# A change to a kernel

A Trainium2 kernel in Tile for eight cores. Each change is traced through the code before it is run; then its result is given, and at the end why.

## The inputs

From the reference program:

~~~python
D_MODEL = 1024
BATCH = 1
SEQ = 1024
DEPTH = 1
HEAD_DIM = 64
GRID_W = 64
NA_HEADS = 8
NA_KH_MAX = 8
NA_KW = 16
NA_QCB = NA_KW
NA_SPAN = 2 * NA_KW
SW_HEADS = 8
SW_KV_HEADS = 2
SW_WINDOW = 128
SW_BLOCK = 128
T5_BUCKETS = 32
T5_MAX_DIST = 128
FFN_HIDDEN = -(-8 * D_MODEL // (3 * 256)) * 256
A_W = NA_HEADS * HEAD_DIM
B_QW = SW_HEADS * HEAD_DIM
B_KVW = SW_KV_HEADS * HEAD_DIM
IN_WIDTHS = [A_W, A_W, A_W, B_QW, B_KVW, B_KVW, D_MODEL, D_MODEL]
IN_WIDTH = sum(IN_WIDTHS)
IN_SPLITS = list(np.cumsum(IN_WIDTHS)[:-1])
RMS_EPS = 1e-6
NEG_INF = -1e30
kernel_name = "hybrid_natten_swa_gated_encoder_block"
_drawn_inputs = setup_float32
def setup_float32(seed: int = 0) -> dict:
    key = jax.random.key(0)
    ks = jax.random.split(key, 18)
    f32 = jnp.float32
    def w(k, shape, fan_in):
        return jax.random.normal(k, shape, f32) * fan_in ** -0.5
    def gain(k, shape):
        return 1.0 + 0.05 * jax.random.normal(k, shape, f32)
    return {
        "x": jax.random.normal(ks[0], (BATCH, SEQ, D_MODEL), f32),
        "norm_mix": gain(ks[1], (DEPTH, D_MODEL)),
        "w_in": w(ks[2], (DEPTH, D_MODEL, IN_WIDTH), D_MODEL),
        "q_norm_a": gain(ks[3], (DEPTH, HEAD_DIM)),
        "k_norm_a": gain(ks[4], (DEPTH, HEAD_DIM)),
        "rpb_a": 0.1 * jax.random.normal(ks[5], (DEPTH, 2 * NA_KH_MAX - 1, 2 * NA_KW - 1, NA_HEADS), f32),
        "q_norm_b": gain(ks[6], (DEPTH, HEAD_DIM)),
        "k_norm_b": gain(ks[7], (DEPTH, HEAD_DIM)),
        "sink_b": 1.0 + 0.5 * jax.random.normal(ks[8], (DEPTH, SW_HEADS), f32),
        "t5_table": 0.1 * jax.random.normal(ks[9], (T5_BUCKETS, SW_HEADS), f32),
        "w_branch_a": w(ks[10], (DEPTH, A_W, D_MODEL), A_W),
        "w_branch_b": w(ks[11], (DEPTH, B_QW, D_MODEL), B_QW),
        "w_out": w(ks[12], (DEPTH, D_MODEL, D_MODEL), D_MODEL),
        "norm_ffn": gain(ks[13], (DEPTH, D_MODEL)),
        "w_gate": w(ks[14], (DEPTH, D_MODEL, FFN_HIDDEN), D_MODEL),
        "w_up": w(ks[15], (DEPTH, D_MODEL, FFN_HIDDEN), D_MODEL),
        "w_down": w(ks[16], (DEPTH, FFN_HIDDEN, D_MODEL), FFN_HIDDEN),
    }
def setup_float32(seed=0):
    import zlib
    import numpy as np
    out = dict(_drawn_inputs(seed))
    spreads = {}
    factors = {'norm_mix': 5.489,
     'q_norm_a': 8.0,
     'k_norm_a': 8.0,
     'rpb_a': 6.878,
     'q_norm_b': 8.0,
     'k_norm_b': 8.0,
     'sink_b': 8.0,
     't5_table': 8.0,
     'norm_ffn': 6.508}
    for name, (base, spread) in spreads.items():
        noise = np.random.default_rng([zlib.crc32(name.encode()), seed]).standard_normal(out[name].shape)
        drawn = base * np.exp(spread * noise) if base else spread * noise
        out[name] = __import__('jax').numpy.asarray(drawn.astype(out[name].dtype))
    for name, factor in factors.items():
        out[name] = (out[name] * factor).astype(out[name].dtype)
    return out
def setup_inputs():
    return {k: jnp.asarray(v).astype(jnp.bfloat16) for k, v in setup_float32(0).items()}
~~~

## The kernel

This version passes the check below.

~~~python
import numpy as np
import ml_dtypes
import concourse.bass as bass
from concourse import mybir
BF = mybir.dt.bfloat16
F16 = mybir.dt.float16
F32 = mybir.dt.float32
AF = mybir.ActivationFunctionType
ALU = mybir.AluOpType
AX = mybir.AxisListType
ALL = ("core_a", "core_b", "hbm")
GROUPS = [list(range(8))]
NEG = -1e30
EPS = 1e-6
SPAN = [0, 8, 24, 32]
TYPE = [0, 1, 1, 2]
NRING = 24
def input_shard_spec():
    return {
        "x": (None, ALL, None),
        "rpb_a": (None, None, None, ALL),
        "sink_b": (None, ALL),
        "t5_table": (None, ALL),
    }
def _t5_onehot():
    rel = np.arange(-128, 129)
    half, max_exact = 16, 8
    ret = (rel > 0).astype(np.int32) * half
    n = np.abs(rel)
    large = max_exact + (np.log(np.maximum(n, 1) / max_exact) / np.log(128 / max_exact) * (half - max_exact)).astype(np.int32)
    large = np.minimum(large, half - 1)
    bucket = ret + np.where(n < max_exact, n, large)
    oh = np.zeros((33, 512), np.float32)
    oh[32] = NEG
    for i, b in enumerate(bucket):
        oh[b, 127 + i] = 1.0
        oh[32, 127 + i] = 0.0
    return oh.astype(ml_dtypes.bfloat16)
def kernel(tc, ins, outs):
    nc = tc.nc
    ET = mybir.EngineType
    pid = nc.partition_id()
    out = outs[0][0]
    x = ins["x"][0]
    w_in = ins["w_in"][0]
    c_onehot = nc.inline_tensor(_t5_onehot(), name="c_onehot")
    c_neg = nc.inline_tensor(np.full((16, 3 * 15 * 32), NEG, np.float32).astype(ml_dtypes.bfloat16), name="c_neg")
    c_ident = nc.inline_tensor(np.eye(128, dtype=np.float16), name="c_ident")
    sel_np = np.zeros((2, 64, 4, 2, 32), np.float32)
    for j in range(4):
        for r in range(2):
            for c in range(32):
                sel_np[r, SPAN[j] + c, j, r, c] = 1.0
    cb_np = np.concatenate([np.eye(128), np.eye(128)[::-1], sel_np.reshape(128, 256)], axis=1)
    c_b = nc.inline_tensor(cb_np.astype(ml_dtypes.bfloat16), name="c_b")
    rskew = nc.dram_tensor("rskew", [3, 16, 15, 32], BF)
    tbrow = nc.dram_tensor("tbrow", [1, 512], BF)
    with tc.sbuf_pool(name="const", bufs=1) as cp, \
         tc.sbuf_pool(name="work", bufs=2) as wp, \
         tc.sbuf_pool(name="ring", bufs=1) as rp, \
         tc.psum_pool(name="ps", bufs=1) as pp, \
         tc.manual_schedule(engines={ET.PE, ET.Activation, ET.DVE, ET.Pool, ET.SP}):
        def ps(tag, shape=(128, 512), dt=F32):
            return pp.tile(list(shape), dt, tag=tag, bufs=2, name="ps_" + tag)
        def f32t():
            return wp.tile([128, 512], F32, tag="f4", bufs=4, name="f4")
        nc.scalar.preload_act_table_set("natural_log_exp_and_others")
        x_own = cp.tile([128, 1024], BF, name="x_own")
        nc.sync.dma_start(out=x_own[:], in_=x)
        wv = w_in.rearrange("(k p) c -> p k c", p=128)
        kv = pid // 4
        wq = [cp.tile([128, 8, 128], BF, name=f"wq{i}") for i in range(3)]
        for i, offs in enumerate(((pid * 64, pid * 64 + 1536), (pid * 64 + 512, kv * 64 + 2048), (kv * 64 + 2176, pid * 64 + 1024))):
            for h, off in enumerate(offs):
                nc.sync.dma_start(out=wq[i][:, :, h * 64:(h + 1) * 64], in_=wv[:, :, bass.ds(off, 64)])
        ident = cp.tile([128, 128], F16, name="ident")
        nc.scalar.dma_start(out=ident[:], in_=c_ident[:, :])
        g_rows = cp.tile([16, 128], BF, name="g_rows")
        nc.scalar.dma_start(out=g_rows[0:8], in_=ins["norm_mix"][0].rearrange("(k p) -> k p", p=128))
        nc.scalar.dma_start(out=g_rows[8:16], in_=ins["norm_ffn"][0].rearrange("(k p) -> k p", p=128))
        cb = cp.tile([128, 512], BF, name="cb")
        identb, flip, sel = cb[:, 0:128], cb[:, 128:256], cb[:, 256:512].rearrange("p (j c) -> p j c", j=4)
        onehot = cp.tile([33, 512], BF, name="onehot")
        t5 = cp.tile([33, 1], BF, name="t5")
        nc.scalar.dma_start(out=onehot[:], in_=c_onehot[:, :])
        gains = cp.tile([128, 2], BF, name="gains")
        sink = cp.tile([128, 1], BF, name="sink")
        hTo = [cp.tile([128, 2, 128], F16, name=f"hTo{h}") for h in range(4)]
        hT = [cp.tile([128, 8, 2, 128], F16, tag=f"big{h}", name=f"hT{h}") for h in range(4)]
        wgi = rp.tile([128, 8, 256], BF, tag="ring", bufs=NRING, name="wgi")
        with tc.collective(replica_groups=GROUPS, shared_outs=[h[:] for h in hT], sems=4) as cc:
            rt = ins["rpb_a"][0, 0:1, 0:1, 0:1]
            nc.gpsimd.dma_start(out=rskew.ap().rearrange("a b c d -> (a b c d)").rearrange("(p f) -> p f", p=16), in_=c_neg[:, :])
            nc.gpsimd.dma_start(out=t5[0:32], in_=ins["t5_table"][:, :])
            def src(off, ap):
                return bass.AP(tensor=rt.tensor, offset=rt.offset + off, ap=ap)
            def dst(off, ap):
                return bass.AP(tensor=rskew.ap().tensor, offset=off, ap=ap)
            TS = 16 * 480
            nc.gpsimd.dma_start(out=dst(TS, [[481, 16], [32, 15], [1, 16]]), in_=src(7, [[0, 16], [31, 15], [1, 16]]))
            nc.gpsimd.dma_start(out=dst(8 * 480, [[481, 8], [32, 15], [1, 16]]), in_=src(7, [[0, 8], [31, 15], [1, 16]]))
            nc.gpsimd.dma_start(out=dst(2 * TS + 8, [[481, 9], [32, 15], [1, 16]]), in_=src(7, [[0, 9], [31, 15], [1, 16]]))
            nc.gpsimd.dma_start(out=dst(0, [[32, 15], [480, 8], [1, 16]]), in_=src(15, [[31, 15], [-1, 8], [1, 16]]))
            nc.gpsimd.dma_start(out=dst(2 * TS + 9 * 480 + 16, [[32, 15], [480, 7], [1, 16]]), in_=src(6, [[31, 15], [-1, 7], [1, 16]]))
            warm = cp.tile([128, 512], BF, name="warm")
            nc.vector.memset(warm[:], 0.0)
            eps1 = cp.tile([128, 1], F32, name="eps1")
            nc.vector.memset(eps1[:], EPS)
            nc.vector.memset(t5[32:33], 1.0)
            blk64 = cp.tile([128, 128], BF, name="blk64")
            nc.vector.memset(blk64[:], 0.0)
            for h in range(2):
                nc.vector.memset(blk64[h * 64:(h + 1) * 64, h * 64:(h + 1) * 64], 1.0 / 64)
            ones = cp.tile([128, 128], BF, name="ones")
            nc.vector.memset(ones[:], 1.0 / 1024)
            bias_r = cp.tile([128, 2, 3, 384], BF, tag="br", name="bias_r")
            nc.vector.memset(bias_r[:], NEG)
            def warm_up(n):
                for _ in range(n):
                    w_ps = ps("s")
                    nc.tensor.matmul(w_ps[:], lhsT=warm[:, 0:128], rhs=warm[:], start=True, stop=True)
            ss = cp.tile([128, 2], F32, name="ss")
            junk = wp.tile([128, 1024], BF, tag="junk", bufs=1, name="junk")
            nc.scalar.activation(junk[:, 0:512], x_own[:, 0:512], AF.Square, accum_out=ss[:, 0:1])
            nc.vector.tensor_tensor_reduce(out=junk[:, 512:1024], in0=x_own[:, 512:1024], in1=x_own[:, 512:1024], scale=1.0, scalar=0.0,
                                           op0=ALU.mult, op1=ALU.add, accum_out=ss[:, 1:2])
            ssb = cp.tile([128, 1], F32, name="ssb")
            nc.vector.tensor_scalar(out=ssb[:], in0=ss[:, 1:2], scalar1=1.0 / 1024, scalar2=EPS, op0=ALU.mult, op1=ALU.add)
            rx = cp.tile([128, 1], F32, name="rx")
            nc.scalar.activation(rx[:], ss[:, 0:1], AF.Ln, bias=ssb[:], scale=1.0 / 1024)
            nc.scalar.activation(rx[:], rx[:], AF.Exp, scale=-0.5)
            ho = wp.tile([128, 1024], F16, tag="x", bufs=5, name="ho")
            warm_up(8)
            gt_ps = ps("tp", (128, 16), F16)
            g16 = cp.tile([16, 128], F16, name="g16")
            nc.vector.tensor_copy(g16[:], g_rows[:])
            nc.tensor.transpose(gt_ps[:], g16[:], ident[0:16, 0:16])
            gT = cp.tile([128, 16], F16, name="gT")
            nc.vector.tensor_copy(gT[:], gt_ps[:])
            g_mix, g_ffn = gT[:, 0:8], gT[:, 8:16]
            nc.vector.tensor_scalar(out=ho[:, 0:512], in0=x_own[:, 0:512], scalar1=rx[:], scalar2=None, op0=ALU.mult)
            nc.scalar.activation(ho[:, 512:1024], x_own[:, 512:1024], AF.Copy, scale=rx[:])
            sent = []
            for h in range(4):
                if h % 2 == 0:
                    tp = ps("tp", (128, 4, 128), F16)
                    for k in range(4):
                        nc.tensor.transpose(tp[:, k], ho[:, (2 * h + k) * 128:(2 * h + k + 1) * 128], ident[:])
                nc.vector.tensor_tensor(out=hTo[h][:], in0=tp[:, 2 * (h % 2):2 * (h % 2) + 2], in1=g_mix[:, 2 * h:2 * h + 2].unsqueeze(2).to_broadcast([128, 2, 128]), op=ALU.mult)
                d = hT[h][:].rearrange("p r k t -> p r (k t)")
                inc = cc.remote_dma_broadcast_einops(d, hTo[h][:].rearrange("p k t -> p (k t)"), remote_sem=cc.sems[h], repeat="R p f -> S p R f")
                sent.append((d, inc))
            tb_ps = ps("o")
            nc.tensor.matmul(tb_ps[0:1, :], lhsT=t5[:], rhs=onehot[:], start=True, stop=True)
            tb_sb = cp.tile([1, 512], BF, name="tb_sb")
            nc.scalar.copy(tb_sb[:], tb_ps[0:1, :])
            warm_up(5)
            for h, (d, inc) in enumerate(sent):
                cc.wait_inc(cc.sems[h], inc, acquire=[d])
        nc.gpsimd.dma_start(out=tbrow[:, :], in_=tb_sb[:])
        for i, (n, p0) in enumerate((("q_norm_a", 0), ("k_norm_a", 0), ("q_norm_b", 64), ("k_norm_b", 64))):
            nc.gpsimd.dma_start(out=gains[p0:p0 + 64, i % 2:i % 2 + 1], in_=ins[n][0].rearrange("(p o) -> p o", o=1))
        nc.gpsimd.dma_start(out=sink[:], in_=ins["sink_b"][0:1, 0:1].to_broadcast([128, 1]))
        nc.gpsimd.dma_start(out=cb[:], in_=c_b[:, :])
        for r in range(16):
            g, rs = r // 8, min(max(r - 4, 0), 8)
            c0 = (rs - 4 * g) * 32
            p0 = (r - 8 * g) * 16
            nc.sync.dma_start(out=bias_r[p0:p0 + 16, g, :, c0:c0 + 256],
                              in_=dst((rs - r + 7) * 32, [[480, 16], [TS, 3], [1, 256]]))
        bias_f = cp.tile([128, 384], BF, name="bias_f")
        nc.sync.dma_start(out=bias_f[:], in_=bass.AP(tensor=tbrow.ap().tensor, offset=0, ap=[[1, 128], [1, 384]]))
        bias_b = cp.tile([128, 384], BF, name="bias_b")
        gain = cp.tile([128, 1], F32, name="gain")
        nc.vector.scalar_tensor_tensor(out=gain[:], in0=gains[:, 0:1], scalar=-0.125, in1=gains[:, 1:2], op0=ALU.mult, op1=ALU.mult)
        nsink = cp.tile([128, 1], F32, name="nsink")
        nc.vector.tensor_scalar(out=nsink[:], in0=sink[:], scalar1=-1.0, scalar2=None, op0=ALU.mult)
        sb_mid = [cp.tile([128, 385], F32, name=f"sb_mid{i}") for i in range(3)]
        sb_end = [cp.tile([128, 257], F32, name=f"sb_end{i}") for i in range(2)]
        for s in sb_mid:
            nc.vector.tensor_copy(s[:, 384:385], nsink[:])
        for s in sb_end:
            nc.vector.tensor_copy(s[:, 256:257], nsink[:])
        def ring(shape, src_ap, name):
            t_ = rp.tile(shape, BF, tag="ring", bufs=NRING, name=name)
            nc.sync.dma_start(out=t_[:], in_=src_ap)
            return t_
        nc.sync.dma_start(out=wgi[:], in_=wv[:, :, bass.ds(pid * 256 + 2304, 256)])
        wab = []
        wba_v = ins["w_branch_a"][0].rearrange("(h d) n -> d h n", d=64)
        wbb_v = ins["w_branch_b"][0].rearrange("(h d) n -> d h n", d=64)
        for i in range(4):
            t_ = rp.tile([128, 2, 1024], BF, tag="ring", bufs=NRING, name="wab")
            nc.sync.dma_start(out=t_[0:64], in_=wba_v[:, 2 * i:2 * i + 2])
            nc.sync.dma_start(out=t_[64:128], in_=wbb_v[:, 2 * i:2 * i + 2])
            wab.append(t_)
        wo_v = ins["w_out"][0].rearrange("(k p) n -> p k n", p=128)
        wo = [ring([128, 2, 1024], wo_v[:, 2 * i:2 * i + 2], "wo") for i in range(4)]
        wg_v = ins["w_gate"][0].rearrange("(k p) n -> p k n", p=128)
        wu_v = ins["w_up"][0].rearrange("(k p) n -> p k n", p=128)
        wd_v = ins["w_down"][0].rearrange("(k p) n -> p k n", p=128)
        ffn_w = []
        for j in range(11):
            gt = ring([128, 8, 256], wg_v[:, :, j * 256:(j + 1) * 256], "gt")
            ut = ring([128, 8, 256], wu_v[:, :, j * 256:(j + 1) * 256], "ut")
            ffn_w.append((gt, ut))
        dn_w = []
        for hf in range(2):
            for i in range(0, 22, 4):
                n = min(4, 22 - i)
                dn_w.append(ring([128, n, 512], wd_v[:, i:i + n, hf * 512:(hf + 1) * 512], "dn"))
        qT = cp.tile([128, 1024], F16, name="qT")
        kT = cp.tile([128, 1024], F16, name="kT")
        qv = qT[0:64].rearrange("p (g j r c) -> p g j r c", g=2, j=4, r=8)
        kvw = kT[0:64].rearrange("p (r c) -> p r c", c=64)
        v_a = cp.tile([128, 4, 4, 64], BF, name="v_a")
        v_t = cp.tile([128, 8, 128], BF, name="v_t")
        pjs, rss, sqs = {}, {}, {}
        def mm_qk(h, i, ks=range(8)):
            if (h, i) not in pjs:
                pjs[h, i] = ps("o" if (h, i) == (1, 0) else "pj")
            for k in ks:
                nc.tensor.matmul(pjs[h, i][:], lhsT=wq[i][:, k], rhs=hT[k // 2][:, 4 * h:4 * h + 4, k % 2], start=(k == 0), stop=(k == 7))
        def sq_qk(h, i):
            sq = wp.tile([128, 512], BF, tag="sq", bufs=2, name="sq")
            nc.scalar.activation(sq[:], pjs[h, i][:], AF.Square)
            sqs[h, i] = sq
        def ms_qk(h, i):
            ms = ps("s")
            nc.tensor.matmul(ms[:], lhsT=blk64, rhs=sqs[h, i][:], start=True, stop=True)
            ln = f32t()
            nc.scalar.activation(ln[:], ms[:], AF.Ln, bias=eps1[:])
            rs = f32t()
            nc.scalar.activation(rs[:], ln[:], AF.Exp, scale=-0.5)
            rss[h, i] = rs
        def nm_qk(h, i):
            pj, rs = pjs[h, i], rss[h, i]
            if i:
                nc.vector.scalar_tensor_tensor(out=kT[:, h * 512:(h + 1) * 512], in0=pj[:], scalar=gain[:], in1=rs[:], op0=ALU.mult, op1=ALU.mult)
            else:
                nc.vector.tensor_tensor(out=qT[64:128, h * 512:(h + 1) * 512], in0=pj[64:128], in1=rs[64:128], op=ALU.mult)
        def nm_qa(h):
            pj, rs = pjs[h, 0], rss[h, 0]
            nc.vector.tensor_tensor(out=qv[:, h], in0=pj[0:64].rearrange("p (r j c) -> p j r c", r=8, j=4),
                                    in1=rs[0:64].rearrange("p (r j c) -> p j r c", r=8, j=4), op=ALU.mult)
        pvs = {}
        def mm_v(t):
            if t % 4 == 0:
                pvs[0] = ps("o", (128, 4, 128))
            for k in range(8):
                nc.tensor.matmul(pvs[0][:, t % 4], lhsT=hT[k // 2][:, t, k % 2], rhs=wq[2][:, k], start=(k == 0), stop=(k == 7))
            if t % 2:
                nc.scalar.copy(v_t[:, t - 1:t + 1], pvs[0][:, t % 4 - 1:t % 4 + 1])
        def mm_sel(G):
            pv = ps("tp")
            for j in range(4):
                for r2 in range(2):
                    nc.tensor.matmul(pv[r2 * 64:(r2 + 1) * 64, j * 64:(j + 1) * 64], lhsT=sel[:, j], rhs=v_t[:, 2 * G + r2, 64:128],
                                     start=True, stop=True)
            nc.scalar.copy(v_a[:, G], pv[:, 0:256].rearrange("p (j d) -> p j d", d=64))
        OT = cp.tile([128, 8, 128], BF, name="OT")
        OTf = OT[:].rearrange("p s t -> p (s t)")
        blk = {}
        def st_score(kind, n):
            s_ps = ps("s")
            if kind == "a":
                g, j = n // 4, n % 4
                nk = ne = 384
                nc.tensor.matmul(s_ps[:, 0:nk], lhsT=qT[0:64, n * 128:(n + 1) * 128],
                                 rhs=kvw[:, 4 * g:4 * g + nk // 32, SPAN[j]:SPAN[j] + 32], start=True, stop=True)
                s = wp.tile([128, 384], F32, tag="s", bufs=2, name="s")
                bias, init = bias_r[:, g, TYPE[j], 0:nk], 1e30
                vs = [v_a[:, g + c, j] for c in range(3)]
            else:
                lo, hi = max(0, n - 1), min(8, n + 2)
                nk = (hi - lo) * 128
                ne = nk + 1
                b0 = (lo - n + 1) * 128
                nc.tensor.matmul(s_ps[:, 0:nk], lhsT=qT[64:128, n * 128:(n + 1) * 128], rhs=kT[64:128, lo * 128:hi * 128], start=True, stop=True)
                s = sb_end[n // 7] if n in (0, 7) else sb_mid[n % 3]
                bias, init = bias_b[:, b0:b0 + nk], nsink[:]
                vs = [v_t[:, lo + c, 0:64] for c in range(hi - lo)]
            blk[kind, n] = (s_ps, s, bias, init, nk, ne, vs)
        def st_exp(kind, n):
            s_ps, s, bias, init, nk, ne, vs = blk[kind, n]
            m = wp.tile([128, 1], F32, tag="m", bufs=4, name="m")
            nc.vector.tensor_tensor_reduce(out=s[:, 0:nk], in0=s_ps[:, 0:nk], in1=bias, scale=1.0, scalar=init,
                                           op0=ALU.add, op1=ALU.min, accum_out=m[:])
            p = wp.tile([128, 385], F16, tag="p", bufs=2, name="p")
            sm = wp.tile([128, 1], F32, tag="sm", bufs=4, name="sm")
            nc.scalar.activation(p[:, 0:ne], s[:, 0:ne], AF.Exp, bias=m[:], scale=-1.0, accum_out=sm[:])
            blk[kind, n] = [p, nk, vs, sm]
        def st_rec(kind, n):
            sm = blk[kind, n][3]
            rs = wp.tile([128, 1], F32, tag="rs", bufs=4, name="rs")
            nc.vector.reciprocal(rs[:], sm[:])
            blk[kind, n][3] = rs
        def st_norm(kind, n):
            p, nk, vs, rs = blk[kind, n]
            pn = wp.tile([128, 384], F16, tag="pn", bufs=2, name="pn")
            nc.vector.tensor_scalar(out=pn[:, 0:nk], in0=p[:, 0:nk], scalar1=rs[:], scalar2=None, op0=ALU.mult)
            blk[kind, n] = [pn, nk, vs]
        def st_pt(kind, n):
            pn, nk, vs = blk[kind, n]
            tp = ps("tp", (128, 3, 128), F16)
            pT = wp.tile([128, 3, 128], F16, tag="pT", bufs=3, name="pT")
            w = nk // 128
            for c in range(w):
                nc.tensor.transpose(tp[:, c], pn[:, c * 128:(c + 1) * 128], ident[:])
            blk[kind, n] += [pT, tp]
        def st_ev(kind, n):
            pn, nk, vs, pT, tp = blk[kind, n]
            w = nk // 128
            if n % 2:
                nc.scalar.copy(pT[:, 0:w], tp[:, 0:w])
            else:
                nc.vector.tensor_copy(pT[:, 0:w], tp[:, 0:w])
        o_of = {}
        def st_o(kind, n):
            pn, nk, vs, pT, tp = blk[kind, n]
            h = n // 4
            if n % 4 == 0:
                o_of[kind] = ps("o")
            o = o_of[kind][0:64] if kind == "a" else o_of[kind][64:128]
            for c, v in enumerate(vs):
                nc.tensor.matmul(o[:, (n % 4) * 128:(n % 4 + 1) * 128], lhsT=v, rhs=pT[:, c], start=(c == 0), stop=(c == len(vs) - 1))
        def st_ot(kind, n):
            h = n // 4
            o = o_of[kind][0:64] if kind == "a" else o_of[kind][64:128]
            if n % 2:
                n0 = n % 4 - 1
                if kind == "a":
                    nc.vector.tensor_copy(OTf[0:64, h * 512:(h + 1) * 512].rearrange("p (r j c) -> p j r c", r=8, j=4)[:, n0:n0 + 2],
                                          o.rearrange("p (j r c) -> p j r c", j=4, r=8)[:, n0:n0 + 2])
                else:
                    nc.scalar.copy(OTf[64:128, (n - 1) * 128:(n + 1) * 128], o[:, n0 * 128:(n0 + 2) * 128])
        egs = [cp.tile([128, 8, 128], F16, name=f"egs{i}") for i in range(2)]
        eg = cp.tile([128, 2, 8, 128], F16, name="eg")
        gp_of = {}
        def st_gate(q):
            u, k = q // 8, q % 8
            i, h = u // 2, u % 2
            if k == 0:
                gp_of[0] = ps("pj")
            nc.tensor.matmul(gp_of[0][:], lhsT=wgi[:, k, i * 128:(i + 1) * 128], rhs=hT[k // 2][:, 4 * h:4 * h + 4, k % 2], start=(k == 0), stop=(k == 7))
            if k == 7:
                nc.scalar.activation(egs[i][:, 4 * h:4 * h + 4], gp_of[0][:].rearrange("p (s t) -> p s t", s=4), AF.Tanh, scale=0.5)
        def send_gate(i):
            d = eg[:, i]
            with tc.collective(replica_groups=GROUPS, shared_outs=[d], sems=1) as cc:
                inc = cc.remote_dma_broadcast_einops(d, egs[i][:], remote_sem=cc.sems[0], rearrange="R p S t -> S p R t")
                cc.wait_inc(cc.sems[0], inc, acquire=[d])
        for p in range(4):
            for h, i in ((0, 0), (0, 1), (1, 0)):
                mm_qk(h, i, (2 * p, 2 * p + 1))
        sq_qk(0, 0)
        sq_qk(0, 1)
        sq_qk(1, 0)
        mm_v(0)
        mm_v(1)
        ms_qk(0, 0)
        ms_qk(0, 1)
        nm_qk(0, 0)
        nm_qa(0)
        nm_qk(0, 1)
        mm_v(2)
        mm_v(3)
        bb_ps = ps("tp")
        nc.tensor.matmul(bb_ps[:, 0:384], lhsT=flip, rhs=bias_f[:], start=True, stop=True)
        nc.vector.tensor_scalar(out=bias_b[:], in0=bb_ps[:, 0:384], scalar1=-1.0, scalar2=None, op0=ALU.mult)
        ms_qk(1, 0)
        nm_qk(1, 0)
        nm_qa(1)
        mm_qk(1, 1)
        sq_qk(1, 1)
        order = [("b", i) for i in range(4)] + [("a", i) for i in range(4)] + [("b", i) for i in range(4, 8)] + [("a", i) for i in range(4, 8)]
        gq = [0]
        def fill(n):
            if n == 0:
                mm_v(4)
                ms_qk(1, 1)
                mm_v(5)
            elif n == 1:
                nm_qk(1, 1)
                for g in range(2):
                    nc.vector.tensor_scalar(out=bias_r[:, g], in0=bias_r[:, g], scalar1=-1.0, scalar2=None, op0=ALU.mult)
                mm_v(6)
            elif n == 2:
                mm_v(7)
                mm_sel(0)
            elif n == 3:
                for G in range(1, 4):
                    mm_sel(G)
            else:
                for _ in range(3):
                    if gq[0] < 32:
                        st_gate(gq[0])
                        gq[0] += 1
        st_score(*order[0])
        for n in range(18):
            if n < 16:
                st_exp(*order[n])
            if 0 <= n - 1 < 16:
                st_rec(*order[n - 1])
            if 0 <= n - 2 < 16:
                st_ev(*order[n - 2])
            if 0 <= n - 1 < 16:
                st_norm(*order[n - 1])
                st_pt(*order[n - 1])
            if n < 15:
                st_score(*order[n + 1])
            if 0 <= n - 3 < 16:
                st_ot(*order[n - 3])
            if 0 <= n - 2 < 16:
                st_o(*order[n - 2])
            fill(n)
            if n == 11:
                send_gate(0)
            if n == 15:
                send_gate(1)
        st_ot(*order[15])
        orecv = wp.tile([128, 8, 128], BF, tag="x", bufs=5, name="orecv")
        with tc.collective(replica_groups=GROUPS, shared_outs=[orecv[:]], sems=1) as cc:
            (recv,) = cc.sems
            inc = cc.remote_dma_broadcast_einops(orecv[:], OT[:], remote_sem=recv, rearrange="R p S t -> S p R t")
            cc.wait_inc(recv, inc, acquire=[orecv[:]])
        warm_up(5)
        nc.scalar.preload_act_table_set("natural_log_exp_and_others")
        yT = wp.tile([128, 8, 128], BF, tag="x", bufs=5, name="yT")
        f = lambda a: a.rearrange("p i t -> p (i t)")
        for hf in range(2):
            pa_ = ps("pj", (128, 4, 128))
            pb_ = ps("s", (128, 4, 128))
            for i in range(4):
                c = hf * 4 + (0, 2, 1, 3)[i]
                for r in range(8):
                    nc.tensor.matmul(pa_[:, i], lhsT=wab[r // 2][0:64, r % 2, c * 128:(c + 1) * 128], rhs=orecv[0:64, r], start=(r == 0), stop=(r == 7))
                    nc.tensor.matmul(pb_[:, i], lhsT=wab[r // 2][64:128, r % 2, c * 128:(c + 1) * 128], rhs=orecv[64:128, r], start=(r == 0), stop=(r == 7))
            ya, yb = f32t(), f32t()
            nc.vector.scalar_tensor_tensor(out=ya[:].rearrange("p (i t) -> p i t", i=2), in0=eg[:, :, 2 * hf:2 * hf + 2].rearrange("p i r t -> p i (r t)"), scalar=1.0, in1=pa_[:].rearrange("p (i r) t -> p i (r t)", i=2), op0=ALU.add, op1=ALU.mult)
            nc.vector.scalar_tensor_tensor(out=yb[:].rearrange("p (i t) -> p i t", i=2), in0=eg[:, :, 4 + 2 * hf:6 + 2 * hf].rearrange("p i r t -> p i (r t)"), scalar=1.0, in1=pb_[:].rearrange("p (i r) t -> p i (r t)", i=2), op0=ALU.add, op1=ALU.mult)
            nc.vector.tensor_tensor(out=f(yT[:, hf * 4:hf * 4 + 4]), in0=ya[:], in1=yb[:], op=ALU.add)
        x2 = cp.tile([128, 1024], F32, tag="br", name="x2")
        x2b = wp.tile([128, 1024], BF, tag="x", bufs=5, name="x2b")
        h2T = wp.tile([128, 8, 128], BF, tag="x", bufs=5, name="h2T")
        sqT = wp.tile([128, 8, 128], BF, tag="x", bufs=5, name="sqT")
        po = [ps("o") for _ in range(2)]
        for ks in (range(4), range(4, 8)):
            for hf in range(2):
                for k in ks:
                    nc.tensor.matmul(po[hf][:], lhsT=yT[:, k - k % 4 + (0, 2, 1, 3)[k % 4]], rhs=wo[k // 2][:, k % 2, hf * 512:(hf + 1) * 512], start=(k == 0), stop=(k == 7))
        def resid(o, hf):
            nc.vector.scalar_tensor_tensor(out=o[:, hf * 512:(hf + 1) * 512], in0=po[hf][:], scalar=0.5, in1=x_own[:, hf * 512:(hf + 1) * 512], op0=ALU.mult, op1=ALU.add)
        resid(x2b, 0)
        resid(x2b, 1)
        for hf in range(2):
            tp = ps("tp", (128, 4, 128), BF)
            for k in range(4):
                nc.tensor.transpose(tp[:, k], x2b[:, hf * 512 + k * 128:hf * 512 + (k + 1) * 128], identb)
            nc.vector.tensor_tensor(out=h2T[:, hf * 4:hf * 4 + 4], in0=tp[:], in1=g_ffn[:, hf * 4:hf * 4 + 4].unsqueeze(2).to_broadcast([128, 4, 128]), op=ALU.mult)
            nc.scalar.activation(sqT[:, hf * 4:hf * 4 + 4], tp[:], AF.Square)
        resid(x2, 0)
        resid(x2, 1)
        rB = cp.tile([128, 128], F32, name="rB")
        def row_scale():
            ms = ps("tp")
            for k in range(8):
                nc.tensor.matmul(ms[:, 0:128], lhsT=ones, rhs=sqT[:, k], start=(k == 0), stop=(k == 7))
            lnB = cp.tile([128, 128], F32, name="lnB")
            nc.scalar.activation(lnB[:], ms[:, 0:128], AF.Ln, bias=eps1[:])
            nc.scalar.activation(rB[:], lnB[:], AF.Exp, scale=-0.5)
            nc.scalar.preload_act_table(AF.Silu)
        us = cp.tile([128, 22, 128], BF, name="us")
        for j in range(11):
            pg = ps("pj" if j % 2 else "s", (128, 4, 128))
            for wi, wt in enumerate(ffn_w[j]):
                for i in range(2):
                    for k in range(8):
                        nc.tensor.matmul(pg[:, wi * 2 + i], lhsT=wt[:, k, i * 128:(i + 1) * 128], rhs=h2T[:, k], start=(k == 0), stop=(k == 7))
            if j == 0:
                row_scale()
            gu = f32t()
            g4 = gu[:].rearrange("p (i t) -> p i t", i=4)
            nc.vector.tensor_tensor(out=g4, in0=pg[:], in1=rB[:].unsqueeze(1).to_broadcast([128, 4, 128]), op=ALU.mult)
            sl = wp.tile([128, 2, 128], F32, tag="sl", bufs=2, name="sl")
            nc.scalar.activation(sl[:], g4[:, 0:2], AF.Silu)
            nc.vector.tensor_tensor(out=us[:, 2 * j:2 * j + 2], in0=g4[:, 2:4], in1=sl[:], op=ALU.mult)
        every = [cp.tile([128, 8, 256], BF, tag=f"big{i}", name="every") for i in range(4)]
        ov = out.rearrange("(r p) f -> p r f", p=128)
        with tc.collective(replica_groups=GROUPS, shared_outs=[e[:] for e in every], sems=4) as cc:
            incs = []
            for i in range(4):
                acc = ps("o" if i < 2 else "tp")
                w0, hf = i % 2 * 256, i // 2
                for k in range(22):
                    nc.tensor.matmul(acc[:, 0:256], lhsT=us[:, k], rhs=dn_w[hf * 6 + k // 4][:, k % 4, w0:w0 + 256], start=(k == 0), stop=(k == 21))
                res = cp.tile([128, 256], BF, name=f"res{i}")
                nc.vector.tensor_tensor(out=res[:], in0=acc[:, 0:256], in1=x2[:, i * 256:(i + 1) * 256], op=ALU.add)
                incs.append(cc.remote_dma_broadcast_einops(every[i][:], res[:], remote_sem=cc.sems[i], repeat="R p f -> S p R f"))
            for i in range(4):
                cc.wait_inc(cc.sems[i], incs[i], acquire=[every[i][:]])
        for i in range(4):
            nc.scalar.dma_start(out=ov[:, :, i * 256:(i + 1) * 256], in_=every[i][:])
~~~

## The check

Each version is built for the chip and then run in the instruction-level simulator with its race detector on. The run must end, and the outputs must be finite and agree with the reference within bounds. A version can fail by a data race, a semaphore race, a deadlock, NaN or inf, wrong values, a read of memory that it has not written, or a refusal by the build. The simulator fills memory that was never written with NaN and refuses most reads of bytes that still belong to an earlier tile. Tile gives a tile its slot at its first write; tiles of one tag take their slots in the order in which the code first writes them, while other ready work may be reordered; a deadlock over slots is found when the kernel is built.

## Change 1, to the kernel above

~~~diff
--- before.py
+++ after.py
@@ -65,12 +65,25 @@
         def f32t():
             return wp.tile([128, 512], F32, tag="f4", bufs=4, name="f4")
         nc.scalar.preload_act_table_set("natural_log_exp_and_others")
+        nc.scalar.dma_start(out=rskew.ap().rearrange("a b c d -> (a b c d)").rearrange("(p f) -> p f", p=16), in_=c_neg[:, :])
         x_own = cp.tile([128, 1024], BF, name="x_own")
         nc.sync.dma_start(out=x_own[:], in_=x)
         wv = w_in.rearrange("(k p) c -> p k c", p=128)
         kv = pid // 4
         wq = [cp.tile([128, 8, 128], BF, name=f"wq{i}") for i in range(3)]
         for i, offs in enumerate(((pid * 64, pid * 64 + 1536), (pid * 64 + 512, kv * 64 + 2048), (kv * 64 + 2176, pid * 64 + 1024))):
+            if i == 2:
+                rt = ins["rpb_a"][0, 0:1, 0:1, 0:1]
+                def src(off, ap):
+                    return bass.AP(tensor=rt.tensor, offset=rt.offset + off, ap=ap)
+                def dst(off, ap):
+                    return bass.AP(tensor=rskew.ap().tensor, offset=off, ap=ap)
+                TS = 16 * 480
+                nc.sync.dma_start(out=dst(TS, [[481, 16], [32, 15], [1, 16]]), in_=src(7, [[0, 16], [31, 15], [1, 16]]))
+                nc.sync.dma_start(out=dst(8 * 480, [[481, 8], [32, 15], [1, 16]]), in_=src(7, [[0, 8], [31, 15], [1, 16]]))
+                nc.sync.dma_start(out=dst(2 * TS + 8, [[481, 9], [32, 15], [1, 16]]), in_=src(7, [[0, 9], [31, 15], [1, 16]]))
+                nc.sync.dma_start(out=dst(0, [[32, 15], [480, 8], [1, 16]]), in_=src(15, [[31, 15], [-1, 8], [1, 16]]))
+                nc.sync.dma_start(out=dst(2 * TS + 9 * 480 + 16, [[32, 15], [480, 7], [1, 16]]), in_=src(6, [[31, 15], [-1, 7], [1, 16]]))
             for h, off in enumerate(offs):
                 nc.sync.dma_start(out=wq[i][:, :, h * 64:(h + 1) * 64], in_=wv[:, :, bass.ds(off, 64)])
         ident = cp.tile([128, 128], F16, name="ident")
@@ -89,19 +102,7 @@
         hT = [cp.tile([128, 8, 2, 128], F16, tag=f"big{h}", name=f"hT{h}") for h in range(4)]
         wgi = rp.tile([128, 8, 256], BF, tag="ring", bufs=NRING, name="wgi")
         with tc.collective(replica_groups=GROUPS, shared_outs=[h[:] for h in hT], sems=4) as cc:
-            rt = ins["rpb_a"][0, 0:1, 0:1, 0:1]
-            nc.gpsimd.dma_start(out=rskew.ap().rearrange("a b c d -> (a b c d)").rearrange("(p f) -> p f", p=16), in_=c_neg[:, :])
             nc.gpsimd.dma_start(out=t5[0:32], in_=ins["t5_table"][:, :])
-            def src(off, ap):
-                return bass.AP(tensor=rt.tensor, offset=rt.offset + off, ap=ap)
-            def dst(off, ap):
-                return bass.AP(tensor=rskew.ap().tensor, offset=off, ap=ap)
-            TS = 16 * 480
-            nc.gpsimd.dma_start(out=dst(TS, [[481, 16], [32, 15], [1, 16]]), in_=src(7, [[0, 16], [31, 15], [1, 16]]))
-            nc.gpsimd.dma_start(out=dst(8 * 480, [[481, 8], [32, 15], [1, 16]]), in_=src(7, [[0, 8], [31, 15], [1, 16]]))
-            nc.gpsimd.dma_start(out=dst(2 * TS + 8, [[481, 9], [32, 15], [1, 16]]), in_=src(7, [[0, 9], [31, 15], [1, 16]]))
-            nc.gpsimd.dma_start(out=dst(0, [[32, 15], [480, 8], [1, 16]]), in_=src(15, [[31, 15], [-1, 8], [1, 16]]))
-            nc.gpsimd.dma_start(out=dst(2 * TS + 9 * 480 + 16, [[32, 15], [480, 7], [1, 16]]), in_=src(6, [[31, 15], [-1, 7], [1, 16]]))
             warm = cp.tile([128, 512], BF, name="warm")
             nc.vector.memset(warm[:], 0.0)
             eps1 = cp.tile([128, 1], F32, name="eps1")
@@ -162,14 +163,15 @@
             nc.gpsimd.dma_start(out=gains[p0:p0 + 64, i % 2:i % 2 + 1], in_=ins[n][0].rearrange("(p o) -> p o", o=1))
         nc.gpsimd.dma_start(out=sink[:], in_=ins["sink_b"][0:1, 0:1].to_broadcast([128, 1]))
         nc.gpsimd.dma_start(out=cb[:], in_=c_b[:, :])
+        bias_f = cp.tile([128, 384], BF, name="bias_f")
         for r in range(16):
+            if r == 8:
+                nc.sync.dma_start(out=bias_f[:], in_=bass.AP(tensor=tbrow.ap().tensor, offset=0, ap=[[1, 128], [1, 384]]))
             g, rs = r // 8, min(max(r - 4, 0), 8)
             c0 = (rs - 4 * g) * 32
             p0 = (r - 8 * g) * 16
             nc.sync.dma_start(out=bias_r[p0:p0 + 16, g, :, c0:c0 + 256],
                               in_=dst((rs - r + 7) * 32, [[480, 16], [TS, 3], [1, 256]]))
-        bias_f = cp.tile([128, 384], BF, name="bias_f")
-        nc.sync.dma_start(out=bias_f[:], in_=bass.AP(tensor=tbrow.ap().tensor, offset=0, ap=[[1, 128], [1, 384]]))
         bias_b = cp.tile([128, 384], BF, name="bias_b")
         gain = cp.tile([128, 1], F32, name="gain")
         nc.vector.scalar_tensor_tensor(out=gain[:], in0=gains[:, 0:1], scalar=-0.125, in1=gains[:, 1:2], op0=ALU.mult, op1=ALU.mult)
@@ -398,6 +400,8 @@
                         gq[0] += 1
         st_score(*order[0])
         for n in range(18):
+            if n < 15:
+                st_score(*order[n + 1])
             if n < 16:
                 st_exp(*order[n])
             if 0 <= n - 1 < 16:
@@ -407,8 +411,6 @@
             if 0 <= n - 1 < 16:
                 st_norm(*order[n - 1])
                 st_pt(*order[n - 1])
-            if n < 15:
-                st_score(*order[n + 1])
             if 0 <= n - 3 < 16:
                 st_ot(*order[n - 3])
             if 0 <= n - 2 < 16:
~~~

### Trace

1. The diff, hunk by hunk.
 - Hunk 1: the NEG fill of DRAM `rskew` moves from the `gpsimd` queue to the `scalar` queue and to the top. `rt`, `src`, `dst`, `TS` and the five patch DMAs move out of the first collective into the `wq` loop at `i == 2`, on `sync`.
 - Hunk 2: the old block is removed. `t5[0:32]` stays on `gpsimd`.
 - Hunk 3: the `bias_f` tile is made before the `for r in range(16)` loop, and its load from `tbrow` is issued at `r == 8`.
 - Hunks 4 and 5: `st_score(*order[n + 1])` moves from after `st_pt` to the head of each trip, before `st_exp(*order[n])`. This touches PSUM tag "s" (`bufs=2`), `qT` and `kT`.

2. Names. `c_neg` and `rskew` exist before the `with`. The trip `i == 2` always runs, so `dst` and `TS` are bound before the `bias_r` loads use `dst((rs - r + 7) * 32, ...)`. Later code rebinds neither. The loop variables `i`, `h` and `off` are not captured by `src` or `dst`, whose `off` is a parameter. No name is read unbound.

3. Fill shape. `rskew` has 3*16*15*32 = 23040 elements, viewed as 16 by 1440. `c_neg` is [16, 3*15*32] = [16, 1440]. Both are bf16, so no cast. The Trainium skill's page on DMA ties casts and accumulation to the GpSimd queue; neither occurs in the fill or in the five patches, since `rpb_a` is bf16 as well. A plain DRAM-to-DRAM copy may therefore go out from SP or Activation.

4. Patch ranges. Patch 1: 7680 + 15*481 + 14*32 + 15 = 15358, inside type 1 (end 15360). Patch 2: 3840 + 7*481 + 448 + 15 = 7670, below 7680. Patch 3: 15360 + 8 + 8*481 + 448 + 15 = 19679, in rows 0 to 8 of type 2, which end at 19680. Patch 4 covers rows 0 to 7 of type 0, ending at 448 + 7*480 + 15 = 3823. Patch 5 starts at 15360 + 4320 + 16 = 19696 and ends at 19696 + 448 + 2880 + 15 = 23039. The five are disjoint, and no destination names an element twice. Sources: patch 4 reaches 15 + 434 + 0 + 15 = 464, the last of 15*31 = 465 elements; its lowest is 15 - 7 = 8. Patch 5 starts at 6 - 6 = 0. All are in bounds. The largest has 16*15 = 240 short runs, far below 65,535. The step of -1 on an SP-issued copy is the least familiar operand; the Trainium skill does not say that it is barred, and no printed line refuses it.

5. Can a patch land before the fill? They are now on different queues. Even on one queue, the Trainium skill's DMA page says that a later DMA is not ordered behind an earlier one's writes, so a completion wait is needed in both versions. The waits come from the framework's access tracking, and both name the tensor `rskew`. That tracking demonstrably reaches hand-built patterns across queues: formerly `gpsimd` wrote through `dst(...)` and `sync` read through `dst(...)`, with no explicit wait printed. Fill to patch is now such a cross-queue pair. SP waits for the fill; the fill waits for nothing on SP. No cycle forms.

6. Patch write to `bias_r` read, now both on `sync`. Does sharing an issuing queue drop the wait? The framework's clocks are kept per DMA processor, apart from the issuing sequencer, so a DMA read of bytes written by a DMA needs the DMA's tick. Between them SP issues only the last `wq` loads before the reads. The dependence is still recorded through the same tensor, so the wait remains.

7. `bias_f`. The load at `r == 8` follows `nc.gpsimd.dma_start(out=tbrow[:, :], in_=tb_sb[:])` in code, which precedes the loop. Its pattern reaches 127 + 383 = 510 of 512. The tile is still written before `rhs=bias_f[:]`. The remaining `bias_r` pieces follow it, and nothing upstream of `tbrow` needs them.

8. Data for the moved scores. Trip 0 issues `order[1]`, b1: `kT` columns 0 to 383, written by `nm_qk(0, 1)`. Trip 1 issues b2: columns 128 to 511, same writer. Trip 2 issues b3: `lo, hi` = 2, 5, columns 256 to 639. Columns from 512 come from `nm_qk(1, 1)` in `fill(1)`, which precedes trip 2's head. Trip 3 issues a0: `kvw` rows 0 to 11, columns up to 767, written. Trip 14 issues a7 and trip 15 issues none. The move crosses only that trip's own `st_exp`..`st_pt`, none of which writes `qT` or `kT`. The read of the right bytes holds.

9. PSUM tag "s" in writing order: score0, score1, ms(1,1), score2, score3, and so on. Steady trip n, say 7: the head writes score8, while score7 awaits `st_exp`. score6 was read in trip 6, so its slot is free. The last trip, 14, writes score15 after exp13. Two slots suffice.

10. Trip 1 is the exception: score2 is written before exp1 in code, with score1 unread and ms(1,1) in between. Is that a slot deadlock? If any free slot serves, ms(1,1)'s slot is released by the `AF.Ln` in `fill(0)`, so score2 fits. If slots rotate, score2 on PE needs exp1 on DVE. exp1 needs score1 (earlier on PE), `bias_b` and `sb_mid[1]`; DVE before it holds exp0, which needs score0. None needs score2, so it resolves.

11. Could strict global code order break that rotating case? The unchanged code already contains the shape on tag "tp": pt2 in trip 3, then `mm_sel(1)`, `mm_sel(2)`, `mm_sel(3)` in `fill(3)`, with pt2 read only by ev2 in trip 4. Rotation would give `mm_sel(2)` pt2's slot. The kernel builds, so one of the two lenient rules holds, and either serves score2.

12. In-order PE against DVE. Trip n now holds score(n+1), pt(n-1), o(n-2). score(n+1) waits at most for exp(n-1), apart from trip 1. exp(n-1) waits for score(n-1) and, for kind "a", a slot of `tag="s", bufs=2` in `wp`, released by the Activation of two blocks before. That tile is still first written in `st_exp`, in unchanged order. Nothing there waits on later PE work. The two live score tiles lie in separate banks, so PE writing one while DVE reads the other does not collide.

13. Tail: `pb_` takes tag "s" after all scores are read, and no SBUF total grows since no tile was added.

14. Weighing. No certain fault appears. The riskiest new access is the same-queue read of `rskew` into `bias_r` after SP-issued patches, closed by the shared tensor in `in_=dst((rs - r + 7) * 32, ...)`, whose writers are tracked per DMA. Next is score2's slot, closed by the `AF.Ln` release in `ms_qk(1, 1)`. The negative-step copy from SP leaves a small residual. The forecast is a pass.

Verdict before the run: it passes the check (chance of passing: 88 in 100).

### Result

The version passed the check.

## Why change 1 passed

A near version produced NaN or inf:

~~~text
concourse.bass_interp.WorkerFailure: Worker process crashed during simulation: 1 (exit code 1), 2 (exit code 1), 3 (exit code 1), 4 (exit code 1), 5 (exit code 1), 6 (exit code 1), 7 (exit code 1), 8 (exit code 1)
Worker 1 raised bass_rust.NonfiniteError: rs_665 has 128 nonfinite elements, 100%
(The other workers' errors are in this exception's `raised`, and on stderr.)
~~~

From that version to this one:

~~~diff
--- before.py
+++ after.py
@@ -66,4 +66,5 @@
             return wp.tile([128, 512], F32, tag="f4", bufs=4, name="f4")
         nc.scalar.preload_act_table_set("natural_log_exp_and_others")
+        nc.scalar.dma_start(out=rskew.ap().rearrange("a b c d -> (a b c d)").rearrange("(p f) -> p f", p=16), in_=c_neg[:, :])
         x_own = cp.tile([128, 1024], BF, name="x_own")
         nc.sync.dma_start(out=x_own[:], in_=x)
@@ -86,5 +87,4 @@
             for h, off in enumerate(offs):
                 nc.sync.dma_start(out=wq[i][:, :, h * 64:(h + 1) * 64], in_=wv[:, :, bass.ds(off, 64)])
-        nc.scalar.dma_start(out=rskew.ap().rearrange("a b c d -> (a b c d)").rearrange("(p f) -> p f", p=16), in_=c_neg[:, :])
         ident = cp.tile([128, 128], F16, name="ident")
         nc.scalar.dma_start(out=ident[:], in_=c_ident[:, :])
~~~

Five patch DMAs write bias values into `rskew`, and `c_neg` covers all 23040 elements, so the result depends on the fill coming first in code. Here it does: `nc.scalar.dma_start(out=rskew.ap()...in_=c_neg[:, :])` stands before the `wq` loop that issues the patches at `i == 2`. Tile orders overlapping writes in code order, across queues too.

The near version has that same line after the loop, and nothing else differs. The fill is then ordered behind the patches and erases them, so every `bias_r` load brings only NEG.

After the negation in `fill(1)` each "a" entry is +1e30 in bf16, which rounds up to about 1.000256e30 (74/128 for a fraction of 73.95/128). A score vanishes beside it in fp32. The minimum starts from `init` = 1e30, so `m` is 1e30 and every exponent is about -2.6e26. Every exponential is 0, `sm` is 0, and `nc.vector.reciprocal(rs[:], sm[:])` gives infinity in all rows. This fits `rs_665 has 128 nonfinite elements, 100%`: `rs` in `st_rec` is [128, 1]. The message names only the tile `rs`, which the reciprocal writes; the link back to the fill is derived from the code. That run is the simulator's; a chip run is not run.

The trace in hindsight. The forecast was right. Step 5 decided it: the fill, moved "to the top", precedes the patches, and the framework's tracking supplies the wait across queues. Step 4's ranges, recounted, hold. One sentence of step 12 is too narrow: "waits at most for exp(n-1), apart from trip 1" leaves out trip 2, where score3 also waits for `nm_qk(1, 1)`, which DVE runs after exp1, as step 8 implies. That write needs `mm_qk(1, 1)` and ms(1,1), both earlier on PE, so step 12's conclusion stands.

Step 5 asked only whether a patch could land before the fill; it did not say that the fill's place in code is what the tracking preserves. Step 14 ranked the `bias_r` read as riskiest, while the near version broke at the fill.

Steps 10 and 11 reasoned over two possible slot rules, and step 11 inferred from the kernel's building; the pass settles that score2 gets its slot. It also settles for the checker the negative-step copy of step 4 and the same-queue wait of step 6. No second fault was named.

To carry over. When a fill and the partial writes over it are moved to different queues, check that the fill still comes first in code, since Tile's dependency tracking preserves code order and will faithfully order a late fill over the data.
